# A change to a kernel

A Trainium2 kernel in raw Bass for eight cores. Each change is traced through the code before it is run; then its result is given, and at the end why.

## The inputs

From the reference program:

~~~python
D_MODEL = 1024
BATCH = 1
SEQ = 512
DEPTH = 1
SSD_EXPAND = 2
SSD_D_INNER = SSD_EXPAND * D_MODEL
SSD_HEAD_DIM = 64
SSD_HEADS = SSD_D_INNER // SSD_HEAD_DIM
SSD_GROUPS = 4
SSD_HEADS_PER_GROUP = SSD_HEADS // SSD_GROUPS
SSD_STATE = 128
SSD_CONV = 4
SSD_CHUNK = 128
SSD_BC = SSD_GROUPS * SSD_STATE
SSD_XBC = SSD_D_INNER + 2 * SSD_BC
SSD_IN = SSD_D_INNER + SSD_XBC + SSD_HEADS
SGU_WIDTH = D_MODEL
SGU_GROUPS = 8
SGU_GROUP_DIM = SGU_WIDTH // SGU_GROUPS
SGU_CHUNK = 128
SGU_IN = 2 * SGU_WIDTH
N_BRANCH = 2
GATE_IN = N_BRANCH * D_MODEL
IN_COLS = SSD_IN + SGU_IN + GATE_IN
MIX_WIDTH = SSD_D_INNER + SGU_WIDTH
D_FF = 2816
FFN_CONV = 3
NORM_EPS = 1e-6
LN_EPS = 1e-5
kernel_name = "hybrid_ssd_sgu_convffn_block"
~~~

The reference program's inputs, by name, type and shape, before any split over the cores:

~~~text
x: float32 [1, 512, 1024]
norm1_w: float32 [1, 1024]
w_in: float32 [1, 1024, 9248]
b_gate: float32 [1, 2048]
conv_a_w: float32 [1, 4, 3072]
conv_a_b: float32 [1, 3072]
dt_bias: float32 [1, 32]
a_log: float32 [1, 32]
d_skip: float32 [1, 32]
ssd_norm_w: float32 [1, 2048]
uv_b: float32 [1, 2048]
v_ln_w: float32 [1, 1024]
v_ln_b: float32 [1, 1024]
w_spatial: float32 [1, 8, 128, 128]
b_spatial: float32 [1, 8, 128]
w_branch: float32 [1, 3072, 1024]
w_out: float32 [1, 1024, 1024]
norm2_w: float32 [1, 1024]
w_up: float32 [1, 1024, 5632]
conv_f_w: float32 [1, 3, 5632]
conv_f_b: float32 [1, 5632]
w_down: float32 [1, 2816, 1024]
final_norm_w: float32 [1024]
~~~

## The kernel

This version passes the check below. Parts that the changes do not touch are left out, as marked.

~~~python
from contextlib import ExitStack
import numpy as np
import concourse.bass as bass
from concourse import mybir
F32 = mybir.dt.float32
F32R = mybir.dt.float32r
ALU = mybir.AluOpType
ACT = mybir.ActivationFunctionType
CORES = 8
P = 128
W = 512
D = 1024
S = 512
NT = S // P
KD = D // P
DI = 2048
NH, HD, NG = 32, 64, 4
HG = NH // NG
SG = 8
FF = 2816
KF = FF // P
CHUNK = 128
OWN = S // CORES
HALO = 2
ROWS = OWN + HALO
WIN = S - ROWS
CWIN = WIN - 4
VA, VB = S - P, S - P - 64
PT = NT - 1
WIN_AT = WIN - PT * P
NORM_EPS, LN_EPS = 1e-6, 1e-5
# ... lines 32 to 34 left out
C_CAW, C_CAB, C_N1, C_N2, C_SN, C_CFW, C_CFB = 0, 96, 120, 128, 136, 152, 284
NPAR = C_CFB + 44
U_B, U_C, U_X, U_Z = 0, 2, (4, 8, 12, 16), (6, 10, 14, 18)
U_V, U_U, U_GB, U_GA, U_PA, U_PB, U_WO, U_UP, U_DOWN = 20, 24, 28, 32, 36, 44, 48, 52, 74
FG = KF // 2
NU = U_DOWN + KF // 2
WARM_UP = 9
FIRST, SECOND = slice(0, 2 * W), slice(2 * W, 4 * W)
QUARTERS = slice(0, W), slice(W, 2 * W)
HALVED = NU - 2
POOL_SQUARES = 6
LOADS, HIGHS = 8, 4
NARROW = (["C"] + [f"z{j}" for j in range(NG)] + ["u0", "u1", "gb0", "gb1", "ga0", "ga1", "pa0", "pa1", "pb0", "pb1",
          "wo0", "wo1"] + [f"up{i}" for i in range(FG)])
ENDS = {"C": U_C + 1, "pa0": U_PA + 3, "pa1": U_PA + 7, "wo0": U_WO + 2, "wo1": U_WO + 3, "up0": U_UP + 2,
# ... lines 50 to 54 left out
JOBS = (["dt", "dtt", "ct"] + [f"bt{t}" for t in range(PT)] + ["sums"] + [f"seg{c}" for c in range(8)] + ["cb"])
for _j in range(NG):
    JOBS += [f"xt{_j}{t}" for t in range(NT)] + (["yt2"] if _j == 3 else [])
    JOBS += [f"st{_j}", f"yd{_j}", f"off{_j}"] + ([f"yt{_j}"] if _j != 2 else [])
JOBS += ["mix0", "mix1", "yb0", "yb1", "m0", "m1", "h0", "h1"] + [f"ut{i}" for i in range(FG)]
J = {name: n for n, name in enumerate(JOBS)}
class Steps:
    def __init__(self, eng, sem):
        self.eng, self.sem, self.k = eng, sem, 0
    def mark(self, ins):
        ins.then_inc(self.sem, 1)
        self.k += 1
        return self.k
    def wait(self, value):
        self.eng.wait_ge(self.sem, value)
    def link(self, ins):
        self.wait(self.mark(ins))
def build_program(nc):
    def given(name, shape):
        return nc.dram_tensor(name, shape, F32, kind="ExternalInput").ap()
# ... lines 75 to 86 left out
    out = nc.dram_tensor("out", (OWN, D), F32, kind="ExternalOutput").ap()
    with ExitStack() as ctx:
        def sb(name, shape, dt=F32):
            return ctx.enter_context(nc.sbuf_tensor(name, shape, dt))
        def sem(name):
            return ctx.enter_context(nc.semaphore(name))
        with nc.sbuf_tensor("raw", [P, LOADS, 4 * W], F32) as raw:
# ... lines 94 to 96 left out
        t1h = sb("t1h", [P, KD * S], F32R)
        t1l = sb("t1l", [P, KD * S], F32R)
        ident = sb("ident", [P, P])
        upto = sb("upto", [P, P])
        after = sb("after", [P, P])
        after_r = sb("after_r", [P, P], F32R)
        adt_h, adt_l = sb("adt_h", [P, NH], F32R), sb("adt_l", [P, NH], F32R)
        ones = sb("ones", [P, P])
        pick = sb("pick", [16, 8], F32R)
        par = sb("par", [P, NPAR])
        valid = sb("valid_sb", [P, NT + 1])
# ... lines 108 to 116 left out
        rsy = sb("rsy", [P, 8])
# ... lines 118 to 126 left out
        with nc.sbuf_tensor("vboth", [P, KD, P], F32R) as vboth:
# ... lines 128 to 131 left out
        cpre = sb("cpre", [P, NG, ROWS])
        with (nc.sbuf_tensor("ybh", [P, KD, ROWS], F32R) as ybh, nc.sbuf_tensor("ybl", [P, KD, ROWS], F32R) as ybl):
# ... lines 134 to 141 left out
        stage = sb("stage", [P, 4, ROWS])
# ... lines 143 to 162 left out
        flat_xw = xw[:, :, :].rearrange("p a n -> p (a n)")
# ... lines 164 to 170 left out
        kr = lambda t, o, n: t[:, o:o + n * ROWS].rearrange("p (k r) -> p k r", k=n)
        fdn = flat_xs[:, 0:KF * OWN].rearrange("p (k r) -> p k r", k=KF)
        mh, ml = kr(t1h, 0, KD), kr(t1l, 0, KD)
        o2 = KD * ROWS
        nh, nl = kr(t1h, o2, KD), kr(t1l, o2, KD)
        hh = va[0:ROWS, 0:D]
        down, down_low = va[0:OWN, 0:D], vb
        xres = lambda c: (xwin, state)[c][0:ROWS, :]
        mm_cols = mm[:, :, :].rearrange("p h r -> p (h r)")
        spare = D + SG * ROWS
        fnw = lambda c: mm_cols[0:ROWS, 0:W] if c else seg[0:ROWS, spare:spare + W]
        ups = flat_xw[0:ROWS, 0:2 * W].rearrange("p (a n) -> p a n", a=2)
        cv = seg[:, 0:8 * OWN].rearrange("p (b f n) -> p b f n", b=2, f=4)
        taps_up = seg[:, 12 * OWN:20 * OWN].rearrange("p (b f n) -> p b f n", b=2, f=4)
        th = lambda k, a, b: t1h[:, k * S + a:k * S + b]
        tl = lambda k, a, b: t1l[:, k * S + a:k * S + b]
        loaded_unit = lambda u: raw[:, u % LOADS, :]
        unit = lambda u: wlo[:, u % LOADS, :]
        high = lambda u: whi[:, u % HIGHS, :]
        wide = ctx.enter_context(nc.psum_tensor("wide", [P, 4, W], F32))
        narrow = ctx.enter_context(nc.psum_tensor("narrow", [P, 2, W], F32))
        aux = ctx.enter_context(nc.psum_tensor("aux", [P, 2, W], F32))
        ssq_bank = narrow[:, 0, 0:2 * NT].rearrange("p (t i) -> p t i", i=2)
        rb_bank = narrow[:, 1, :]
        bank = lambda job: aux[:, J[job] % 2, :]
        nbank = lambda g: narrow[0:ROWS, NARROW.index(g) % 2, :]
        loaded = [sem(f"loaded{i}") for i in range(LOADS)]
        quarter_in, half_in = ([sem(f"{part}_in{i}") for i in range(2)] for part in ("quarter", "half"))
        quarter_hi, quarter_lo = sem("quarter_hi"), sem("quarter_lo")
        hi_ready, lo_ready = sem("hi_ready"), sem("lo_ready")
        units_done = sem("units_done")
        wide_free = [sem(f"wide_free{i}") for i in range(4)]
        narrow_free = [sem(f"narrow_free{i}") for i in range(2)]
        aux_ready = sem("aux_ready")
# ... lines 205 to 222 left out
        y_ready, y_sq, ya_hi, ya_lo = sem("y_ready"), sem("y_sq"), sem("ya_hi"), sem("ya_lo")
        sp_ready, v_ready, yb_ready, yb_hi = sem("sp_ready"), sem("v_ready"), sem("yb_ready"), sem("yb_hi")
        m_done, m_hi = sem("m_done"), sem("m_hi")
        h_sq, hn_hi, hn_lo, r2_ready = sem("h_sq"), sem("hn_hi"), sem("hn_lo"), sem("r2_ready")
        f_conv, f_silu, f_prod = sem("f_conv"), sem("f_silu"), sem("f_prod")
        both_ready, vb_low, vb_sum = sem("both_ready"), sem("vb_low"), sem("vb_sum")
        down_done, down_moved = sem("down_done"), sem("down_moved")
# ... lines 230 to 232 left out
        def wait_lo(eng, u):
            eng.wait_ge(lo_ready, u + 1)
        def wait_bank(eng, job):
            eng.wait_ge(aux_ready, J[job] + 1)
        def wait_end(eng, group):
            eng.wait_ge(units_done, ENDS[group] + 1)
        free_bank = lambda job: aux_free[J[job] % 2]
        free_narrow = lambda g: narrow_free[NARROW.index(g) % 2]
        def wait_freed(eng, job):
            eng.wait_ge(free_bank(job), J[job] // 2 + 1)
        def wait_taken(eng, group):
            eng.wait_ge(free_narrow(group), NARROW.index(group) // 2 + 1)
        per_head = lambda ap, n: ap.unsqueeze(2).to_broadcast([n, HG, HD])
        by_head = lambda ap: ap.rearrange("p (h d) -> p h d", h=HG)
        by_row = lambda ap: ap[:, 0:4 * ROWS].rearrange("p (f r) -> p f r", f=4)
        block = ctx.enter_context(nc.Block())
        @block.sync
        def _(sp_eng):
            sp_eng.dma_start(par[:, :], chan).then_inc(par_in, 16)
            for u in range(NU):
                if u >= LOADS:
                    sp_eng.wait_ge(units_done, u - LOADS + 1)
                if u == 0:
                    for i, part in enumerate(QUARTERS):
                        sp_eng.dma_start(loaded_unit(0)[:, part], units[0, :, part]).then_inc(quarter_in[i], 16)
                        if i == 0:
                            sp_eng.dma_start(xk(0), x_cols[:, 0, :]).then_inc(x_in[0], 16)
                    sp_eng.dma_start(wdt, w_dt).then_inc(wdt_in, 16)
                    sp_eng.dma_start(xk(1), x_cols[:, 1, :]).then_inc(x_in[1], 16)
                    sp_eng.dma_start(loaded_unit(0)[:, SECOND], units[0, :, SECOND]).then_inc(loaded[0], 16)
                    for k in range(2, KD):
                        sp_eng.dma_start(xk(k), x_cols[:, k, :]).then_inc(x_in[k], 16)
                elif u >= HALVED:
                    sp_eng.dma_start(loaded_unit(u)[:, FIRST], units[u, :, FIRST]).then_inc(half_in[u - HALVED], 16)
                    sp_eng.dma_start(loaded_unit(u)[:, SECOND], units[u, :, SECOND]).then_inc(loaded[u % LOADS], 16)
                else:
                    sp_eng.dma_start(loaded_unit(u), units[u]).then_inc(loaded[u % LOADS], 16)
                if u == 1:
                    sp_eng.dma_start(valid[:, :], valid_in).then_inc(small_in, 16)
                    sp_eng.dma_start(heads[:, :, :].rearrange("p a n -> p (a n)"),
                                     heads_in.rearrange("a n -> (a n)").partition_broadcast(P)).then_inc(small_in, 16)
                    for r in range(2):
                        sp_eng.dma_start(bias2[8 * r:8 * r + 8, :], bias_in).then_inc(small_in, 16)
                    sp_eng.dma_start(sbias[:, :], sb_in).then_inc(small_in, 16)
            for c in range(2):
                sp_eng.wait_ge(final[c], 1)
            sp_eng.dma_start(out, down).then_inc(stored, 16)
            sp_eng.wait_ge(stored, 16)
        @block.gpsimd
        def _(pool):
            G = nc.gpsimd
            st = Steps(pool, pool_steps)
            n_root = [0]
            def root(dst, src, n):
                n_root[0] += 1
                pool.wait_ge(msq_ready, n_root[0])
                G.tensor_tensor(dst, src, minus_half[0:n, 0:dst.shape[1]], ALU.pow).then_inc(rst_ready, 1)
# ... lines 290 to 346 left out
            def gated(j):
                wait_freed(pool, f"yd{j}")
                wait_taken(pool, f"z{j}")
                G.tensor_tensor(zs[:, j % 3, :], yt[:, :], zs[:, j % 3, :], ALU.mult).then_inc(y_ready, 1)
# ... lines 351 to 367 left out
            root(rsy[0:ROWS, 3:4], msy[0:ROWS, 3:4], ROWS)
            def product(i):
                pool.wait_ge(f_silu, i + 1)
                G.tensor_tensor(fdn[:, 2 * i:2 * i + 2, :], cv[:, i % 2, 0:2, :], cv[:, i % 2, 2:4, :],
                                ALU.mult).then_inc(f_prod, 1)
            for i in range(2, FG):
                if i == 2:
                    product(0)
                product(i - 1)
            product(FG - 1)
            root(rsy[0:OWN, 4:5], msy[0:OWN, 4:5], OWN)
        @block.scalar
        def _(act):
            A = nc.scalar.activation
            nxt = [0]
            def hi_to(last):
                while nxt[0] <= min(last, U_DOWN - 1):
                    u = nxt[0]
                    if u >= HIGHS:
                        act.wait_ge(units_done, u - HIGHS + 1)
                    act.wait_ge(loaded[u % LOADS], 16 * (u // LOADS + 1))
                    part = slice(0, 4 * W) if u else SECOND
                    A(high(u)[:, part], loaded_unit(u)[:, part], ACT.Copy).then_inc(hi_ready, 1)
                    nxt[0] += 1
            col = lambda c: par[:, c:c + 1]
            def first_taps(u_end, tile):
                for f in range(4):
                    act.wait_ge(units_done, u_end + 1)
                    A(xs[:, f, :], wide[:, f, :], ACT.Identity, bias=col(C_CAB + tile + f),
                      scale=col(C_CAW + 72 + tile + f)).then_inc(first_tap, 1)
            def silus(n):
                for f in range(4):
                    act.wait_ge(conv_ready, 4 * n + f + 1)
                    A(xs[:, f, :], xs[:, f, :], ACT.Silu).then_inc(silu_ready, 1)
            def square(k):
                A(sq(k), xk(k), ACT.Square).then_inc(squares, 1)
            act.wait_ge(consts, 8)
            A(warm[:, :], minus_half[:, 0:1], ACT.Copy)
            def quarter(i):
                act.wait_ge(quarter_in[i], 16)
                A(high(0)[:, QUARTERS[i]], loaded_unit(0)[:, QUARTERS[i]], ACT.Copy).then_inc(quarter_hi, 1)
            quarter(0)
            act.wait_ge(par_in, 16)
            for k in range(KD):
                act.wait_ge(x_in[k], 16)
                A(th(k, 0, S), xk(k), ACT.Copy, scale=col(C_N1 + k)).then_inc(t1_hi, 1)
                if k == 0:
                    quarter(1)
                    act.wait_ge(wdt_in, 16)
                    A(wdts[:, :, 0:NH], wdt, ACT.Copy).then_inc(wdt_hi, 1)
                elif k <= POOL_SQUARES:
                    if k == 1:
# ... lines 420 to 424 left out
            act.wait_ge(consts, 12)
            A(after_r[:, :], after[:, :], ACT.Copy).then_inc(after_rounded, 1)
            A(pick[:, :], picked, ACT.Copy).then_inc(bias_hi, 1)
            A(bias_h.bitcast(F32R), bias2, ACT.Copy).then_inc(bias_hi, 1)
# ... lines 429 to 462 left out
            def decays(first):
                for c in range(first, first + 4):
                    wait_bank(act, f"seg{c}")
                    A(seg[:, c * 4 * ROWS:(c + 1) * 4 * ROWS], bank(f"seg{c}")[:, 0:4 * ROWS],
                      ACT.Exp).then_inc(free_bank(f"seg{c}"), 1)
# ... lines 468 to 474 left out
            def z_rows(j):
                wait_end(act, f"z{j}")
                if j == 3:
                    act.wait_ge(y_sq, 1)
                A(zs[:, j % 3, :], nbank(f"z{j}"), ACT.Silu).then_inc(free_narrow(f"z{j}"), 1)
            def window_x(j):
                wait_bank(act, f"xt{j}{PT}")
                if j:
                    wait_bank(act, f"yd{j - 1}")
                A(xwin[:, :], bank(f"xt{j}{PT}"), ACT.Copy).then_inc(free_bank(f"xt{j}{PT}"), 1)
            def keep_state(j):
                wait_bank(act, f"st{j}")
                if j:
                    wait_bank(act, f"off{j - 1}")
                A(state[:, :], bank(f"st{j}"), ACT.Copy).then_inc(free_bank(f"st{j}"), 1)
            def y_split(j):
                wait_freed(act, f"yt{j}")
                A(yah[:, 4 * j:4 * j + 4, :], stage[:, :, :], ACT.Copy).then_inc(ya_hi, 1)
                act.wait_ge(y_ready, j + 1)
                A(zs[:, j % 3, :], zs[:, j % 3, :], ACT.Square, accum_out=ssq[0:ROWS, j:j + 1]).then_inc(y_sq, 1)
            def v_rows(c):
                cut = slice(c * W, (c + 1) * W)
                act.wait_ge(units_done, U_V + 2 * c + 2)
                A(vb[:, cut], wide[64:P, 2 * c + 1, :], ACT.Copy).then_inc(vb_low, 1)
                A(va[:, cut], wide[:, 2 * c, :], GELU).then_inc(wide_free[2 * c], 1)
            def v_second(c):
                cut = slice(c * W, (c + 1) * W)
                act.wait_ge(vb_sum, c + 1)
                A(vb[:, cut], vb[:, cut], GELU).then_inc(wide_free[2 * c + 1], 1)
            GELU = ACT.Gelu_apprx_tanh
# ... lines 505 to 545 left out
            def u_rows(c):
                wait_end(act, f"u{c}")
                A(uu[:, c * W:(c + 1) * W], nbank(f"u{c}"), GELU).then_inc(free_narrow(f"u{c}"), 1)
            def gate_rows(name, dst, c):
                wait_end(act, f"{name}{c}")
                A(dst[:, c * W:(c + 1) * W], nbank(f"{name}{c}"),
                  ACT.Sigmoid).then_inc(free_narrow(f"{name}{c}"), 1)
            hi_to(ENDS["u0"] + 3)
            u_rows(0)
# ... lines 555 to 564 left out
            gate_rows("ga", ga, 1)
            def split_bank(job, dst, done):
                wait_bank(act, job)
                A(dst, by_row(bank(job)), ACT.Copy).then_inc(done, 1)
            hi_to(U_PA + 7)
            for c in range(2):
                split_bank(f"yb{c}", ybh[:, 4 * c:4 * c + 4, :], yb_hi)
            hi_to(U_PB + 4)
            split_bank("m0", mh[:, 0:4, :], m_hi)
            hi_to(U_WO + 3)
            split_bank("m1", mh[:, 4:8, :], m_hi)
            def split_h(c, buf):
                wait_freed(act, f"h{c}")
                A(nh[:, 4 * c:4 * c + 4, :], buf[:, :, :], ACT.Copy).then_inc(hn_hi, 1)
                if c:
                    act.wait_ge(h_sq, 1)
                A(sink, hh[:, c * W:(c + 1) * W], ACT.Square, accum_out=ssq[0:ROWS, 8 + c:9 + c]).then_inc(h_sq, 1)
            hi_to(ENDS["wo0"] + 4)
            split_h(0, stage)
            hi_to(ENDS["wo1"] + 4)
            split_h(1, cpre)
            def up_rows(i):
                wait_end(act, f"up{i}")
                if i >= 2:
                    wait_bank(act, f"ut{i - 2}")
                A(ups[:, i % 2, :], nbank(f"up{i}"), ACT.Copy,
                  scale=rsy[0:ROWS, 5:6]).then_inc(free_narrow(f"up{i}"), 1)
            def silu_up(i):
                act.wait_ge(f_conv, i + 1)
                A(cv[:, i % 2, 0:2, :], cv[:, i % 2, 0:2, :], ACT.Silu).then_inc(f_silu, 1)
            hi_to(ENDS["up0"] + 2)
            act.wait_ge(r2_ready, 1)
            for i in range(FG):
                e = ENDS[f"up{i}"]
                hi_to(e + 2)
                up_rows(i)
                if i == 2:
                    silu_up(0)
                if i >= 2:
                    hi_to(e + 3)
                    silu_up(i - 1)
            hi_to(U_DOWN + 5)
            silu_up(FG - 1)
            hi_to(NU - 1)
            for c in range(2):
                act.wait_ge(down_done, c + 1)
                A(down_low[:, c * W:(c + 1) * W], wide[OWN:2 * OWN, c, :], ACT.Copy).then_inc(down_moved, 1)
            for c in range(2):
                act.wait_ge(out_sum, c + 1)
                act.wait_ge(h_sq, 2 + c)
                A(sink[0:OWN, :], down[:, c * W:(c + 1) * W], ACT.Square,
                  accum_out=ssq[0:OWN, 10 + c:11 + c]).then_inc(h_sq, 1)
            act.wait_ge(rst_ready, 5)
            act.wait_ge(weighted, 2)
            A(down[:, W:D], fnw(1)[0:OWN, :], ACT.Copy, scale=rsy[0:OWN, 4:5]).then_inc(final[1], 1)
        @block.vector
        def _(dve):
            V = nc.vector
            st = Steps(dve, dve_steps)
            nxt = [0]
            def lo_to(last):
                while nxt[0] <= min(last, U_DOWN - 1):
                    u = nxt[0]
                    part = slice(0, 4 * W) if u else SECOND
                    dve.wait_ge(hi_ready, u + 1)
                    V.tensor_tensor(unit(u)[:, part], loaded_unit(u)[:, part], high(u)[:, part].bitcast(F32),
                                    ALU.subtract).then_inc(lo_ready, 1)
                    nxt[0] += 1
            col = lambda c: par[:, c:c + 1]
            cols = lambda c, n: par[:, c:c + 4].unsqueeze(2).to_broadcast([P, 4, n])
            all_tiles = lambda ap: ap.unsqueeze(1).to_broadcast([P, NT, NH])
            def add_square(k):
                dve.wait_ge(*((squares, k + 1) if k < POOL_SQUARES else (pool_squares, k - POOL_SQUARES + 1)))
                if k > 1:
                    st.wait(k - 1)
                assert st.mark(V.tensor_tensor(sq(0), sq(0), sq(k), ALU.add)) == k
            def quarter(i):
                dve.wait_ge(quarter_hi, i + 1)
                part = QUARTERS[i]
                V.tensor_tensor(unit(0)[:, part], loaded_unit(0)[:, part], high(0)[:, part].bitcast(F32),
                                ALU.subtract).then_inc(quarter_lo, 1)
            quarter(0)
            dve.wait_ge(par_in, 16)
            for k in range(KD):
                dve.wait_ge(t1_hi, k + 1)
                V.scalar_tensor_tensor(tl(k, 0, S), xk(k), col(C_N1 + k), th(k, 0, S).bitcast(F32), ALU.mult,
                                       ALU.subtract).then_inc(t1_lo, 1)
                if k == 0:
                    quarter(1)
                    dve.wait_ge(wdt_hi, 1)
                    V.tensor_tensor(wdts[:, :, NH:2 * NH], wdt, wdts[:, :, 0:NH].bitcast(F32),
                                    ALU.subtract).then_inc(wdt_lo, 1)
                if k > 1:
                    if k == 2:
# ... lines 659 to 673 left out
            def normed_low(k):
                dve.wait_ge(t1_hi, KD + k + 1)
                V.tensor_tensor(tl(k, 0, S), xk(k), th(k, 0, S).bitcast(F32), ALU.subtract).then_inc(t1_lo, 1)
# ... lines 677 to 761 left out
            def turned_y(j):
                wait_bank(dve, f"yt{j}")
                if j:
                    dve.wait_ge(ya_lo, j)
                V.tensor_tensor(stage[:, :, :], by_row(bank(f"yt{j}")), cols(C_SN + 4 * j, ROWS),
                                ALU.mult).then_inc(free_bank(f"yt{j}"), 1)
            def turned_y_low(j):
                dve.wait_ge(ya_hi, j + 1)
                V.tensor_tensor(yal[:, 4 * j:4 * j + 4, :], stage[:, :, :], yah[:, 4 * j:4 * j + 4, :].bitcast(F32),
                                ALU.subtract).then_inc(ya_lo, 1)
            def weighted_x(j):
                if j:
                    wait_bank(dve, f"st{j - 1}")
                for t in range(PT):
                    wait_bank(dve, f"xt{j}{t}")
                    V.tensor_tensor(by_head(xw[:, t, :]), by_head(bank(f"xt{j}{t}")),
                                    per_head(wgt[:, t, j * HG:(j + 1) * HG], P),
                                    ALU.mult).then_inc(free_bank(f"xt{j}{t}"), 1)
            def scan(j):
                wait_bank(dve, f"off{j}")
                if j:
                    dve.wait_ge(y_ready, j)
                V.tensor_tensor(by_head(yt[:, :]), by_head(bank(f"off{j}")[0:ROWS, :]),
                                per_head(er[0:ROWS, PT, j * HG:(j + 1) * HG], ROWS),
                                ALU.mult).then_inc(free_bank(f"off{j}"), 1)
                wait_freed(dve, f"off{j}")
                V.tensor_tensor(yt[:, :], yt[:, :], bank(f"yd{j}")[0:ROWS, :], ALU.add).then_inc(free_bank(f"yd{j}"), 1)
# ... lines 789 to 809 left out
            def v_add(c):
                cut = slice(c * W, (c + 1) * W)
                dve.wait_ge(vb_low, c + 1)
                V.tensor_tensor(vb[:, cut], wide[0:64, 2 * c + 1, :], vb[:, cut], ALU.add).then_inc(vb_sum, 1)
# ... lines 814 to 849 left out
            def mean_square(dst, a, b, n):
                total = ssq[0:dst.shape[0], 15:16]
                st.link(V.tensor_tensor(total, a, b, ALU.add))
                V.tensor_scalar(dst, total, 1.0 / n, NORM_EPS, ALU.mult, ALU.add).then_inc(msq_ready, 1)
# ... lines 854 to 856 left out
            def low_bank(job, done, n, dst, top):
                dve.wait_ge(done, n)
                V.tensor_tensor(dst, by_row(bank(job)), top.bitcast(F32), ALU.subtract).then_inc(free_bank(job), 1)
            lo_to(U_PA + 3)
            for c in range(2):
                wait_bank(dve, f"mix{c}")
                V.tensor_tensor(yb[:, c * W:(c + 1) * W].rearrange("p (g d) -> p g d", g=4),
                                bank(f"mix{c}")[0:ROWS, :].rearrange("p (g d) -> p g d", g=4),
                                sbias[:, 4 * c:4 * c + 4].unsqueeze(2).to_broadcast([ROWS, 4, P]),
                                ALU.add).then_inc(free_bank(f"mix{c}"), 1)
            dve.wait_ge(rst_ready, 3)
            def branch_a(c):
                lo_to(ENDS[f"pa{c}"] + 1)
                wait_end(dve, f"pa{c}")
                wait_taken(dve, f"ga{c}")
                cut = slice(c * W, (c + 1) * W)
                V.scalar_tensor_tensor(mg[:, cut], nbank(f"pa{c}"), rsy[0:ROWS, 0:1], ga[:, cut], ALU.mult,
                                       ALU.mult).then_inc(free_narrow(f"pa{c}"), 1)
            branch_a(0)
            lo_to(U_PA + 7)
# ... lines 877 to 879 left out
            for c in range(2):
# ... lines 881 to 883 left out
                wait_taken(dve, f"gb{c}")
                V.tensor_tensor(ptmp, nbank(f"pb{c}"), gb[:, cut], ALU.mult).then_inc(free_narrow(f"pb{c}"), 1)
                wait_taken(dve, f"pb{c}")
                wait_taken(dve, f"pa{c}")
# ... lines 888 to 895 left out
            def residual(c):
                wait_end(dve, f"wo{c}")
                V.tensor_tensor(hh[:, c * W:(c + 1) * W], nbank(f"wo{c}"), xres(c),
                                ALU.add).then_inc(free_narrow(f"wo{c}"), 1)
            def turned_h(c, buf):
                wait_bank(dve, f"h{c}")
                V.tensor_tensor(buf[:, :, :], by_row(bank(f"h{c}")), cols(C_N2 + 4 * c, ROWS),
                                ALU.mult).then_inc(free_bank(f"h{c}"), 1)
            def turned_h_low(c, buf):
                dve.wait_ge(hn_hi, c + 1)
                V.tensor_tensor(nl[:, 4 * c:4 * c + 4, :], buf[:, :, :], nh[:, 4 * c:4 * c + 4, :].bitcast(F32),
                                ALU.subtract).then_inc(hn_lo, 1)
            lo_to(ENDS["wo0"] + 2)
            residual(0)
            turned_h(0, stage)
            turned_h_low(0, stage)
            residual(1)
            lo_to(ENDS["wo1"] + 2)
            turned_h(1, cpre)
            turned_h_low(1, cpre)
            dve.wait_ge(h_sq, 2)
            mean_square(msy[0:ROWS, 3:4], ssq[0:ROWS, 8:9], ssq[0:ROWS, 9:10], D)
            lo_to(U_UP + 2)
            dve.wait_ge(rst_ready, 4)
            V.tensor_tensor(rsy[0:ROWS, 5:6], rsy[0:ROWS, 3:4], valid[0:ROWS, NT:NT + 1], ALU.mult).then_inc(r2_ready, 1)
            def conv_up(i):
                wait_bank(dve, f"ut{i}")
                if i >= 2:
                    dve.wait_ge(f_prod, i - 1)
                halves = lambda ap: ap.rearrange("p (a f) n -> p a f n", a=2)
                per_channel = lambda c: (par[:, c:c + 2 * KF].rearrange("p (a k) -> p a k", a=2)[:, :, 2 * i:2 * i + 2]
                                         .unsqueeze(3).to_broadcast([P, 2, 2, OWN]))
                src, dst = halves(by_row(bank(f"ut{i}"))), halves(cv[:, i % 2, :, :])
                near, far = halves(taps_up[:, 0, :, :]), halves(taps_up[:, 1, :, :])
                tap = lambda n, to: V.tensor_tensor(to, src[:, :, :, n:n + OWN], per_channel(C_CFW + 44 * n), ALU.mult)
                if i:
                    dve.wait_ge(f_conv, i)
                own, one = st.mark(tap(2, dst)), st.mark(tap(1, near))
                tap(0, far).then_inc(free_bank(f"ut{i}"), 1)
                st.wait(own)
                own = st.mark(V.tensor_tensor(dst, dst, per_channel(C_CFB), ALU.add))
                wait_freed(dve, f"ut{i}")
                st.wait(one)
                st.link(V.tensor_tensor(near, near, far, ALU.add))
                st.wait(own)
                V.tensor_tensor(dst, dst, near, ALU.add).then_inc(f_conv, 1)
            for i in range(2, FG):
                if i == 2:
                    lo_to(ENDS["up1"] + 2)
                    conv_up(0)
                lo_to(ENDS[f"up{i}"] + 1)
                conv_up(i - 1)
            lo_to(U_DOWN + 3)
            conv_up(FG - 1)
            lo_to(NU - 1)
            dve.wait_ge(fnw_in, 32)
            for c in range(2):
                cut = slice(c * W, (c + 1) * W)
                dve.wait_ge(down_moved, c + 1)
                V.tensor_tensor(down[:, cut], wide[0:OWN, c, :], down_low[:, cut], ALU.add).then_inc(out_sum, 1)
            for c in range(2):
                dve.wait_ge(out_sum, c + 1)
                V.tensor_tensor(fnw(c)[0:OWN, :], down[:, c * W:(c + 1) * W], fnw(c)[0:OWN, :],
                                ALU.mult).then_inc(weighted, 1)
            dve.wait_ge(h_sq, 4)
            mean_square(msy[0:OWN, 4:5], ssq[0:OWN, 10:11], ssq[0:OWN, 11:12], D)
            dve.wait_ge(weighted, 1)
            dve.wait_ge(rst_ready, 5)
            V.tensor_scalar(down[:, 0:W], fnw(0)[0:OWN, :], rsy[0:OWN, 4:5], None, ALU.mult).then_inc(final[0], 1)
        @block.tensor
        def _(pe):
            MM = nc.tensor.matmul
            turn = nc.tensor.transpose
            n_job = [0]
            def job(name):
                n = n_job[0]
                assert JOBS[n] == name, (JOBS[n], name)
                if n >= 2:
                    pe.wait_ge(aux_free[n % 2], n // 2)
                n_job[0] += 1
                return aux[:, n % 2, :]
            def weights(u, kk, w0, w1, of):
                return of(u)[:, kk * W + w0:kk * W + w1]
            def by_channels(u, half, use, between=lambda kk: None):
                if u:
                    wait_lo(pe, u)
# ... lines 982 to 1014 left out
            def open_narrow(name):
                n = NARROW.index(name)
                if n >= 2:
                    pe.wait_ge(narrow_free[n % 2], n // 2)
            win_h = lambda half: lambda kk: th(4 * half + kk, WIN, S)
            win_l = lambda half: lambda kk: tl(4 * half + kk, WIN, S)
            def window(name, u, half, biased=None, between=lambda kk: None):
                if half == 0:
                    open_narrow(name)
                by_places(u, [(nbank(name), win_h(half), win_l(half))], half == 0, half == 1,
                          biased if half == 0 else None, between)
            part = lambda t, q: lambda kk: t[:, 4 * q + kk, :]
            def deep(name, u, q, n, ah, al, between=lambda kk: None):
                if q == 0:
                    open_narrow(name)
                by_places(u, [(nbank(name), part(ah, q), part(al, q))], q == 0, q == n - 1, None, between)
# ... lines 1031 to 1035 left out
                def between(kk):
                    k = 4 * half + kk
                    if k == 0:
                        pe.wait_ge(wdt_lo, 1)
                    for i, a in enumerate((th, tl)):
                        ins = MM(b_dt[0:2 * NH, :], wdts[:, k, :], a(k, 0, S), start=k == 0 and i == 0,
                                 stop=k == KD - 1 and i == 1)
                    ins.then_inc(slice_used if k < KD - 1 else aux_ready, 1)
                    if k == 3:
                        pe.wait_ge(dve_steps, KD - 1)
                        for t in range(NT):
                            ins = MM(ssq_bank[:, t, :], sq(0)[:, t * P:(t + 1) * P], ones[:, 0:2], start=True,
                                     stop=True)
                        ins.then_inc(ssq_ready, 1)
                    if k == 4:
                        pe.wait_ge(diag_ready, NT)
                        MM(rb_bank, ones[:, :], diag[:, :], start=True, stop=True).then_inc(rb_ready, 1)
# ... lines 1053 to 1065 left out
            def c_places(kk):
                if kk == 3:
                    b = job("ct")
                    wait_taken(pe, "C")
                    for f in range(4):
                        ins = turn(b[:, f * (S - CWIN):(f + 1) * (S - CWIN)], crow[:, f * P:(f + 1) * P],
                                   ident[0:S - CWIN, 0:S - CWIN])
                    ins.then_inc(aux_ready, 1)
            def b_places(t):
                if t == PT:
                    return
                if t == 0:
                    pe.wait_ge(silu_ready, 4)
                b = job(f"bt{t}")
                for g in range(NG):
                    ins = turn(b[:, g * P:(g + 1) * P], xs[:, g, t * P:(t + 1) * P], ident[:, :])
                ins.then_inc(aux_ready, 1)
# ... lines 1083 to 1092 left out
            def segments(c):
                b = job(f"seg{c}")
                pe.wait_ge(after_rounded, 1)
                pe.wait_ge(vseg_ready, 2 * c + 2)
                for part in (yah, yal):
                    ins = MM(b[:, 0:4 * ROWS], after_r[:, :], vseg(part, c).rearrange("p a r -> p (a r)"),
                             start=part is yah, stop=part is yal)
                ins.then_inc(aux_ready, 1)
            window("z0", U_Z[0], 0)
            window("z0", U_Z[0] + 1, 1, None, segments)
            def places(j):
                def between(t):
                    if t == 0:
                        pe.wait_ge(silu_ready, 4 * (j + 2))
                    b = job(f"xt{j}{t}")
                    for f in range(4):
                        ins = turn(b[:, f * P:(f + 1) * P], xs[:, f, t * P:(t + 1) * P], ident[:, :])
                    ins.then_inc(aux_ready, 1)
                return between
# ... lines 1112 to 1127 left out
            def from_state(j):
                b = job(f"off{j}")
                wait_freed(pe, f"st{j}")
                MM(b[0:ROWS, :], cwin[:, j, :], state[:, :], start=True, stop=True).then_inc(aux_ready, 1)
            def turn_rows(name, src, c, ready, n):
                b = job(name)
                pe.wait_ge(ready, n)
                for f in range(4):
                    ins = turn(b[:, f * ROWS:(f + 1) * ROWS], src[0:ROWS, c * W + f * P:c * W + (f + 1) * P],
                               ident[0:ROWS, 0:ROWS])
                ins.then_inc(aux_ready, 1)
            def before(j):
                def between(kk):
                    if j == 1:
                        segments(4 + kk)
                        if kk == 3:
                            b = job("cb")
                            pe.wait_ge(cwin_ready, 1)
                            pe.wait_ge(bwin_ready, 1)
                            for g in range(NG):
                                ins = MM(b[:, g * ROWS:(g + 1) * ROWS], bwin[:, g, :], cwin[:, g, :], start=True, stop=True)
                            ins.then_inc(aux_ready, 1)
                    elif kk == 0:
                        from_state(j - 2)
                    elif kk == 3 and j < NG:
                        turn_rows(f"yt{j - 2}", zs[:, (j - 2) % 3, :], 0, y_ready, j - 1)
# ... lines 1154 to 1205 left out
            def mix():
                pe.wait_ge(sp_ready, 1)
                pe.wait_ge(v_ready, 2)
                for c in range(2):
                    b = job(f"mix{c}")
                    for g in range(4 * c, 4 * c + 4):
                        cut = b[0:ROWS, (g % 4) * P:(g % 4 + 1) * P]
                        MM(cut, sp[:, g, :], va[:, g * P:(g + 1) * P], start=True, stop=False)
                        ins = MM(cut, sp2[:, g, :], vb[:, g * P:(g + 1) * P], start=False, stop=True)
                    ins.then_inc(aux_ready, 1)
            pe.wait_ge(ya_lo, NG)
            for c in range(2):
# ... lines 1218 to 1224 left out
            for c in range(2):
                for q in range(2):
                    wait_freed(pe, f"yb{q}")
                    deep(f"pb{c}", U_PB + 2 * c + q, q, 2, ybh, ybl)
                    if (c, q) == (1, 0):
                        turn_rows("m0", mg, 0, m_done, 1)
            wait_freed(pe, "m0")
            deep("wo0", U_WO, 0, 2, mh, ml)
            turn_rows("m1", mg, 1, m_done, 2)
            deep("wo1", U_WO + 1, 0, 2, mh, ml)
            wait_freed(pe, "m1")
            deep("wo0", U_WO + 2, 1, 2, mh, ml)
            def turn_h(c):
                n = NARROW.index(f"wo{c}")
                return lambda kk: turn_rows(f"h{c}", hh, c, narrow_free[n % 2], n // 2 + 1) if kk == 1 else None
            deep("wo1", U_WO + 3, 1, 2, mh, ml, turn_h(0))
            pe.wait_ge(hn_lo, 1)
            deep("up0", U_UP, 0, 2, nh, nl, turn_h(1))
            deep("up1", U_UP + 1, 0, 2, nh, nl)
            pe.wait_ge(hn_lo, 2)
            deep("up0", U_UP + 2, 1, 2, nh, nl)
            deep("up1", U_UP + 3, 1, 2, nh, nl)
            def turn_up(i):
                turn_rows(f"ut{i}", ups[:, i % 2, :], 0, free_narrow(f"up{i}"), NARROW.index(f"up{i}") // 2 + 1)
            turn_up(0)
            for i in range(2, FG):
                deep(f"up{i}", U_UP + 2 * i, 0, 2, nh, nl)
                turn_up(i - 1)
                deep(f"up{i}", U_UP + 2 * i + 1, 1, 2, nh, nl)
            for d in range(KF // 2):
                u = U_DOWN + d
                last = d == KF // 2 - 1
# ... lines 1257 to 1259 left out
                if u < HALVED:
                    pe.wait_ge(loaded[u % LOADS], 16 * (u // LOADS + 1))
                pe.wait_ge(f_prod, d + 1)
                for c in range(2):
                    if u >= HALVED:
                        if c == 0:
                            pe.wait_ge(half_in[u - HALVED], 16)
                        else:
                            pe.wait_ge(loaded[u % LOADS], 16 * (u // LOADS + 1))
                    for kk in range(2):
                        ins = MM(wide[kk * OWN:(kk + 1) * OWN, c, :], fdn[:, 2 * d + kk, :],
# ... lines 1271 to 1275 left out
                        ins.then_inc(down_done, 1)
                if not last:
                    ins.then_inc(units_done, 1)
                if d == 0:
                    turn_up(FG - 1)
            assert n_job[0] == len(JOBS)
def lay_units(w_in, w_branch, w_out, w_up, w_down):
    units = np.empty((NU, P, 4, W), np.float32)
    def quad(u, w, k0, cols):
        units[u] = w[k0 * P:(k0 + 4) * P, cols].reshape(4, P, W).transpose(1, 0, 2)
    def group(u, w, c0, depth=2):
        for q in range(depth):
            quad(u + q, w, 4 * q, slice(c0, c0 + W))
    group(U_B, w_in, B0)
    group(U_C, w_in, C0)
    for j in range(NG):
        group(U_X[j], w_in, X0 + j * W)
        group(U_Z[j], w_in, Z0 + j * W)
    for c in range(2):
        for u, c0 in ((U_V, V0), (U_U, U0), (U_GB, GB0), (U_GA, GA0)):
            group(u + 2 * c, w_in, c0 + c * W)
        group(U_PB + 2 * c, w_branch[DI:], c * W)
        group(U_PA + 4 * c, w_branch[:DI], c * W, 4)
        for q in range(2):
            quad(U_WO + 2 * q + c, w_out, 4 * q, slice(c * W, (c + 1) * W))
    for i in range(FG):
        cols = np.r_[2 * i * P:(2 * i + 2) * P, FF + 2 * i * P:FF + (2 * i + 2) * P]
        for q in range(2):
            quad(U_UP + 2 * q + i if i < 2 else U_UP + 2 * i + q, w_up, 4 * q, cols)
    for d in range(KF // 2):
        units[U_DOWN + d] = w_down[2 * d * P:(2 * d + 2) * P].reshape(2, P, 2, W).transpose(1, 2, 0, 3).reshape(P, 4, W)
    return units.reshape(NU, P, 4 * W)
# ... lines 1308 to 1331 left out
        valid = np.zeros((P, NT + 1), np.float32)
# ... lines 1333 to 1355 left out
~~~

## The check

Each version is built for the chip and then run in the instruction-level simulator with its race detector on. The run must end, and the outputs must be finite and agree with the reference within bounds. A version can fail by a data race, a semaphore race, a deadlock, NaN or inf, wrong values, a read of memory that it has not written, or a refusal by the build. The simulator fills memory that was never written with NaN and refuses most reads of bytes that still belong to an earlier tile.

## Change 1, to the kernel above

~~~diff
--- before.py
+++ after.py
@@ -56,7 +56,7 @@
 for _j in range(NG):
     JOBS += [f"xt{_j}{t}" for t in range(NT)] + (["yt2"] if _j == 3 else [])
     JOBS += [f"st{_j}", f"yd{_j}", f"off{_j}"] + ([f"yt{_j}"] if _j != 2 else [])
-JOBS += ["mix0", "mix1", "yb0", "yb1", "m0", "m1", "h0", "h1"] + [f"ut{i}" for i in range(FG)]
+JOBS += ["mix0", "mix1", "yb0", "yb1", "m0", "m1", "h0", "h1", "rows2"]
 J = {name: n for n, name in enumerate(JOBS)}
 class Steps:
     def __init__(self, eng, sem):
@@ -171,15 +171,16 @@
         kr = lambda t, o, n: t[:, o:o + n * ROWS].rearrange("p (k r) -> p k r", k=n)
         fdn = flat_xs[:, 0:KF * OWN].rearrange("p (k r) -> p k r", k=KF)
         mh, ml = kr(t1h, 0, KD), kr(t1l, 0, KD)
-        o2 = KD * ROWS
-        nh, nl = kr(t1h, o2, KD), kr(t1l, o2, KD)
+        n2 = lambda k: (stage, cpre)[k // 4][:, k % 4, :]
         hh = va[0:ROWS, 0:D]
         down, down_low = va[0:OWN, 0:D], vb
         xres = lambda c: (xwin, state)[c][0:ROWS, :]
         mm_cols = mm[:, :, :].rearrange("p h r -> p (h r)")
         spare = D + SG * ROWS
         fnw = lambda c: mm_cols[0:ROWS, 0:W] if c else seg[0:ROWS, spare:spare + W]
-        ups = flat_xw[0:ROWS, 0:2 * W].rearrange("p (a n) -> p a n", a=2)
+        scaled = flat_xw[:, 0:2 * 4 * ROWS].rearrange("p (b f r) -> p b f r", b=2, f=4)
+        row_scale = flat_xw[:, 2 * 4 * ROWS:2 * 4 * ROWS + ROWS]
+        row_diag = flat_xw[0:ROWS, 2 * 4 * ROWS + ROWS:2 * 4 * ROWS + 2 * ROWS]
         cv = seg[:, 0:8 * OWN].rearrange("p (b f n) -> p b f n", b=2, f=4)
         taps_up = seg[:, 12 * OWN:20 * OWN].rearrange("p (b f n) -> p b f n", b=2, f=4)
         th = lambda k, a, b: t1h[:, k * S + a:k * S + b]
@@ -194,6 +195,7 @@
         rb_bank = narrow[:, 1, :]
         bank = lambda job: aux[:, J[job] % 2, :]
         nbank = lambda g: narrow[0:ROWS, NARROW.index(g) % 2, :]
+        up_bank = lambda i: narrow[:, NARROW.index(f"up{i}") % 2, :]
         loaded = [sem(f"loaded{i}") for i in range(LOADS)]
         quarter_in, half_in = ([sem(f"{part}_in{i}") for i in range(2)] for part in ("quarter", "half"))
         quarter_hi, quarter_lo = sem("quarter_hi"), sem("quarter_lo")
@@ -223,7 +225,7 @@
         y_ready, y_sq, ya_hi, ya_lo = sem("y_ready"), sem("y_sq"), sem("ya_hi"), sem("ya_lo")
         sp_ready, v_ready, yb_ready, yb_hi = sem("sp_ready"), sem("v_ready"), sem("yb_ready"), sem("yb_hi")
         m_done, m_hi = sem("m_done"), sem("m_hi")
-        h_sq, hn_hi, hn_lo, r2_ready = sem("h_sq"), sem("hn_hi"), sem("hn_lo"), sem("r2_ready")
+        h_sq, r2_ready, rows_ready = sem("h_sq"), sem("r2_ready"), sem("rows_ready")
         f_conv, f_silu, f_prod = sem("f_conv"), sem("f_silu"), sem("f_prod")
         both_ready, vb_low, vb_sum = sem("both_ready"), sem("vb_low"), sem("vb_sum")
         down_done, down_moved = sem("down_done"), sem("down_moved")
@@ -370,18 +372,15 @@
                 pool.wait_ge(f_silu, i + 1)
                 G.tensor_tensor(fdn[:, 2 * i:2 * i + 2, :], cv[:, i % 2, 0:2, :], cv[:, i % 2, 2:4, :],
                                 ALU.mult).then_inc(f_prod, 1)
-            for i in range(2, FG):
-                if i == 2:
-                    product(0)
-                product(i - 1)
-            product(FG - 1)
+            for i in range(FG):
+                product(i)
             root(rsy[0:OWN, 4:5], msy[0:OWN, 4:5], OWN)
         @block.scalar
         def _(act):
             A = nc.scalar.activation
             nxt = [0]
             def hi_to(last):
-                while nxt[0] <= min(last, U_DOWN - 1):
+                while nxt[0] <= min(last, U_UP - 1):
                     u = nxt[0]
                     if u >= HIGHS:
                         act.wait_ge(units_done, u - HIGHS + 1)
@@ -573,39 +572,20 @@
             split_bank("m0", mh[:, 0:4, :], m_hi)
             hi_to(U_WO + 3)
             split_bank("m1", mh[:, 4:8, :], m_hi)
-            def split_h(c, buf):
-                wait_freed(act, f"h{c}")
-                A(nh[:, 4 * c:4 * c + 4, :], buf[:, :, :], ACT.Copy).then_inc(hn_hi, 1)
+            def square_h(c):
+                act.wait_ge(narrow_free[NARROW.index(f"wo{c}") % 2], NARROW.index(f"wo{c}") // 2 + 1)
                 if c:
                     act.wait_ge(h_sq, 1)
                 A(sink, hh[:, c * W:(c + 1) * W], ACT.Square, accum_out=ssq[0:ROWS, 8 + c:9 + c]).then_inc(h_sq, 1)
-            hi_to(ENDS["wo0"] + 4)
-            split_h(0, stage)
-            hi_to(ENDS["wo1"] + 4)
-            split_h(1, cpre)
-            def up_rows(i):
-                wait_end(act, f"up{i}")
-                if i >= 2:
-                    wait_bank(act, f"ut{i - 2}")
-                A(ups[:, i % 2, :], nbank(f"up{i}"), ACT.Copy,
-                  scale=rsy[0:ROWS, 5:6]).then_inc(free_narrow(f"up{i}"), 1)
+            square_h(0)
+            square_h(1)
+            wait_bank(act, "rows2")
+            A(row_scale, bank("rows2")[:, 0:ROWS], ACT.Copy).then_inc(rows_ready, 1)
             def silu_up(i):
                 act.wait_ge(f_conv, i + 1)
                 A(cv[:, i % 2, 0:2, :], cv[:, i % 2, 0:2, :], ACT.Silu).then_inc(f_silu, 1)
-            hi_to(ENDS["up0"] + 2)
-            act.wait_ge(r2_ready, 1)
             for i in range(FG):
-                e = ENDS[f"up{i}"]
-                hi_to(e + 2)
-                up_rows(i)
-                if i == 2:
-                    silu_up(0)
-                if i >= 2:
-                    hi_to(e + 3)
-                    silu_up(i - 1)
-            hi_to(U_DOWN + 5)
-            silu_up(FG - 1)
-            hi_to(NU - 1)
+                silu_up(i)
             for c in range(2):
                 act.wait_ge(down_done, c + 1)
                 A(down_low[:, c * W:(c + 1) * W], wide[OWN:2 * OWN, c, :], ACT.Copy).then_inc(down_moved, 1)
@@ -623,7 +603,7 @@
             st = Steps(dve, dve_steps)
             nxt = [0]
             def lo_to(last):
-                while nxt[0] <= min(last, U_DOWN - 1):
+                while nxt[0] <= min(last, U_UP - 1):
                     u = nxt[0]
                     part = slice(0, 4 * W) if u else SECOND
                     dve.wait_ge(hi_ready, u + 1)
@@ -897,57 +877,48 @@
                 wait_end(dve, f"wo{c}")
                 V.tensor_tensor(hh[:, c * W:(c + 1) * W], nbank(f"wo{c}"), xres(c),
                                 ALU.add).then_inc(free_narrow(f"wo{c}"), 1)
-            def turned_h(c, buf):
+            def turned_h(c):
                 wait_bank(dve, f"h{c}")
-                V.tensor_tensor(buf[:, :, :], by_row(bank(f"h{c}")), cols(C_N2 + 4 * c, ROWS),
+                V.tensor_tensor((stage, cpre)[c][:, :, :], by_row(bank(f"h{c}")), cols(C_N2 + 4 * c, ROWS),
                                 ALU.mult).then_inc(free_bank(f"h{c}"), 1)
-            def turned_h_low(c, buf):
-                dve.wait_ge(hn_hi, c + 1)
-                V.tensor_tensor(nl[:, 4 * c:4 * c + 4, :], buf[:, :, :], nh[:, 4 * c:4 * c + 4, :].bitcast(F32),
-                                ALU.subtract).then_inc(hn_lo, 1)
-            lo_to(ENDS["wo0"] + 2)
+            lo_to(U_UP - 1)
             residual(0)
-            turned_h(0, stage)
-            turned_h_low(0, stage)
+            turned_h(0)
             residual(1)
-            lo_to(ENDS["wo1"] + 2)
-            turned_h(1, cpre)
-            turned_h_low(1, cpre)
+            turned_h(1)
             dve.wait_ge(h_sq, 2)
             mean_square(msy[0:ROWS, 3:4], ssq[0:ROWS, 8:9], ssq[0:ROWS, 9:10], D)
-            lo_to(U_UP + 2)
             dve.wait_ge(rst_ready, 4)
-            V.tensor_tensor(rsy[0:ROWS, 5:6], rsy[0:ROWS, 3:4], valid[0:ROWS, NT:NT + 1], ALU.mult).then_inc(r2_ready, 1)
+            st.link(V.tensor_tensor(rsy[0:ROWS, 5:6], rsy[0:ROWS, 3:4], valid[0:ROWS, NT:NT + 1], ALU.mult))
+            V.tensor_scalar(row_diag, ident[0:ROWS, 0:ROWS], rsy[0:ROWS, 5:6], None, ALU.mult).then_inc(r2_ready, 1)
+            dve.wait_ge(rows_ready, 1)
             def conv_up(i):
-                wait_bank(dve, f"ut{i}")
                 if i >= 2:
                     dve.wait_ge(f_prod, i - 1)
                 halves = lambda ap: ap.rearrange("p (a f) n -> p a f n", a=2)
                 per_channel = lambda c: (par[:, c:c + 2 * KF].rearrange("p (a k) -> p a k", a=2)[:, :, 2 * i:2 * i + 2]
                                          .unsqueeze(3).to_broadcast([P, 2, 2, OWN]))
-                src, dst = halves(by_row(bank(f"ut{i}"))), halves(cv[:, i % 2, :, :])
+                wait_end(dve, f"up{i}")
+                rows = scaled[:, i % 2, :, :]
+                V.tensor_tensor(rows, by_row(up_bank(i)), row_scale.unsqueeze(1).to_broadcast([P, 4, ROWS]),
+                                ALU.mult).then_inc(free_narrow(f"up{i}"), 1)
+                wait_taken(dve, f"up{i}")
+                src, dst = halves(rows), halves(cv[:, i % 2, :, :])
                 near, far = halves(taps_up[:, 0, :, :]), halves(taps_up[:, 1, :, :])
                 tap = lambda n, to: V.tensor_tensor(to, src[:, :, :, n:n + OWN], per_channel(C_CFW + 44 * n), ALU.mult)
                 if i:
                     dve.wait_ge(f_conv, i)
                 own, one = st.mark(tap(2, dst)), st.mark(tap(1, near))
-                tap(0, far).then_inc(free_bank(f"ut{i}"), 1)
+                two = st.mark(tap(0, far))
                 st.wait(own)
                 own = st.mark(V.tensor_tensor(dst, dst, per_channel(C_CFB), ALU.add))
-                wait_freed(dve, f"ut{i}")
+                st.wait(two)
                 st.wait(one)
                 st.link(V.tensor_tensor(near, near, far, ALU.add))
                 st.wait(own)
                 V.tensor_tensor(dst, dst, near, ALU.add).then_inc(f_conv, 1)
-            for i in range(2, FG):
-                if i == 2:
-                    lo_to(ENDS["up1"] + 2)
-                    conv_up(0)
-                lo_to(ENDS[f"up{i}"] + 1)
-                conv_up(i - 1)
-            lo_to(U_DOWN + 3)
-            conv_up(FG - 1)
-            lo_to(NU - 1)
+            for i in range(FG):
+                conv_up(i)
             dve.wait_ge(fnw_in, 32)
             for c in range(2):
                 cut = slice(c * W, (c + 1) * W)
@@ -1238,19 +1209,32 @@
                 n = NARROW.index(f"wo{c}")
                 return lambda kk: turn_rows(f"h{c}", hh, c, narrow_free[n % 2], n // 2 + 1) if kk == 1 else None
             deep("wo1", U_WO + 3, 1, 2, mh, ml, turn_h(0))
-            pe.wait_ge(hn_lo, 1)
-            deep("up0", U_UP, 0, 2, nh, nl, turn_h(1))
-            deep("up1", U_UP + 1, 0, 2, nh, nl)
-            pe.wait_ge(hn_lo, 2)
-            deep("up0", U_UP + 2, 1, 2, nh, nl)
-            deep("up1", U_UP + 3, 1, 2, nh, nl)
-            def turn_up(i):
-                turn_rows(f"ut{i}", ups[:, i % 2, :], 0, free_narrow(f"up{i}"), NARROW.index(f"up{i}") // 2 + 1)
-            turn_up(0)
+            def up_unit(i, u, half, between=lambda kk: None):
+                name = f"up{i}"
+                if half == 0:
+                    open_narrow(name)
+                pe.wait_ge(loaded[u % LOADS], 16 * (u // LOADS + 1))
+                wait_freed(pe, f"h{half}")
+                for kk in range(4):
+                    for f in range(4):
+                        for t in range(2):
+                            ins = MM(up_bank(i)[t * 64:(t + 1) * 64, f * ROWS:(f + 1) * ROWS],
+                                     weights(u, kk, f * P + t * 64, f * P + (t + 1) * 64, loaded_unit),
+                                     n2(4 * half + kk), start=half == 0 and kk == 0 and f == 0,
+                                     stop=half == 1 and kk == 3 and f == 3)
+                    if kk == 3:
+                        ins.then_inc(units_done, 1)
+                    between(kk)
+            up_unit(0, U_UP, 0, turn_h(1))
+            up_unit(1, U_UP + 1, 0)
+            up_unit(0, U_UP + 2, 1)
+            b = job("rows2")
+            pe.wait_ge(r2_ready, 1)
+            MM(b[:, 0:ROWS], ones[0:ROWS, :], row_diag, start=True, stop=True).then_inc(aux_ready, 1)
+            up_unit(1, U_UP + 3, 1)
             for i in range(2, FG):
-                deep(f"up{i}", U_UP + 2 * i, 0, 2, nh, nl)
-                turn_up(i - 1)
-                deep(f"up{i}", U_UP + 2 * i + 1, 1, 2, nh, nl)
+                up_unit(i, U_UP + 2 * i, 0)
+                up_unit(i, U_UP + 2 * i + 1, 1)
             for d in range(KF // 2):
                 u = U_DOWN + d
                 last = d == KF // 2 - 1
@@ -1276,8 +1260,6 @@
                         ins.then_inc(down_done, 1)
                 if not last:
                     ins.then_inc(units_done, 1)
-                if d == 0:
-                    turn_up(FG - 1)
             assert n_job[0] == len(JOBS)
 def lay_units(w_in, w_branch, w_out, w_up, w_down):
     units = np.empty((NU, P, 4, W), np.float32)
~~~

### Trace

1. The diff in order.
 - `JOBS`: `ut{i}` leaves, `rows2` enters after `h1`.
 - Views: `nh`, `nl` and `ups` leave. `n2` (over `stage`, `cpre`), `scaled`, `row_scale`, `row_diag` (over `flat_xw`) and `up_bank` (128 partitions of `narrow`) enter.
 - Semaphores: `hn_hi`, `hn_lo` leave; `rows_ready` enters.
 - Pool: the product loop is flat.
 - ACT: `hi_to` stops at `U_UP - 1`; `square_h`, the `row_scale` copy and a flat `silu_up` loop.
 - DVE: `lo_to` stops at 51; `turned_h` without lows; `row_diag`; `conv_up` scales from PSUM into `scaled`.
 - PE: `up_unit` with fp32 weights from `raw`, `rows2`, no `turn_up`.

2. Job order. PE calls `h0` inside wo1's second half at kk 1, `h1` inside `up_unit(0, U_UP, 0, turn_h(1))` at kk 1, then `rows2`. That equals the list, so the asserts in `job` and at the end hold. `rows2` shares its aux bank with `h0`; `job` waits for `aux_free[n % 2] >= n // 2`, which includes the increment by `turned_h(0)`. No later job needs `rows2` freed.

3. Narrow slots. Counting `NARROW`: wo0 = 15, wo1 = 16, up0 = 17, up1 = 18, up2 = 19, up10 = 27. up0 takes bank 1 and waits for 17 // 2 = 8, the eight odd groups 1 to 15, the last freed by `residual(0)`. up1 takes bank 0 and waits for 9, through wo1. up2 takes bank 1 and waits for 9, which the scaling multiply of `conv_up(0)` supplies. up10 waits for 13 on bank 1: groups 1 to 25, up8 last. Each group is freed once. While DVE reads up0 in bank 1, PE runs unit 55 in bank 0, so no bank is shared.

4. Can the accumulation in `up_unit` lose sums? `start=half == 0 and kk == 0 and f == 0` is true for t = 0 (partitions 0 to 63) and t = 1 (64 to 127). The Trainium skill's PSUM page says that such a matmul clears the written bits of the whole bank on the quadrants it writes only. So t = 0 clears quadrants 0 and 1, t = 1 clears 2 and 3, each before any f = 1 write there. For f = 1, 2, 3 at kk 0 the bits are clear and the write overwrites; from kk 1 on they are set and it adds. Columns 66f to 66f+65 are disjoint and end at 264, below 512. The page names this as a working idiom, and says the last flag has no effect on hardware, so on the chip `stop` on f = 3 alone does no harm. Half 1 of up0 (unit 54) comes after up1's half 0 in the other bank, which does not clear bank 1.

5. Operand shapes. Stationary `weights(u, kk, f*P + t*64, ...)` is [128, 64] fp32, moving `n2(4*half + kk)` is [128, 66] fp32, output [64, 66] at partition 0 or 64. The down product already writes at partition 64 with 64 rows. In `lay_units`, column block f of an up unit is channel block 2i+f for f < 2 and the second-half blocks after, the order that `turn_rows` gave before. Units 52, 53, 54, 55 match `U_UP + 2*q + i`.

6. Do the raw weights still stand when PE reads them? For u = 52 PE waits `loaded[4] >= 16*7`; the seventh load of slot 4 is units 4, 12, ..., 52. `lo_to` and `hi_to` stop at 51, so nothing rewrites the slot if `wlo` shares the bytes of `raw`. SP reloads the slot for unit 60 after `units_done >= 53`, incremented by unit 52's last matmul. PE completes matmuls in order, so that covers them all. For u = 73: slot 1, count 160, ten loads. It holds.

7. A cycle among the waits? DVE runs `lo_to(51)` before `residual(0)`. ACT's high of 51 needs units_done 48, reached after pb. `residual(0)` needs 51, from unit 50, whose low is ready. wo1's half 1 turns h0 after `residual(0)`. Unit 52 waits `wait_freed(pe, "h0")`, given by `turned_h(0)`, then at kk 1 waits for `residual(1)`, which needs units_done 52 from unit 51, already done. Unit 54 waits for h1 freed. `rows2` waits for `r2_ready`: DVE needs h_sq 2, and ACT's two squares wait only for the residuals and, the second, for the first; then msq 4, Pool's root, rst_ready 4. ACT then copies, `rows_ready` reaches 1, DVE enters `conv_up(0)`. Units 52 to 54 need none of it. No cycle.

8. `stage` and `cpre`: written by `turned_h`, read by PE after `wait_freed`, never written again. `square_h` waits for `narrow_free` at 8 on bank 1 or 9 on bank 0, which is completion of the write of `hh`. `sink` is now written a little earlier; its placement is left out and is not guessed at.

9. The scale. `rsy` column 5 is linked before `row_diag` reads it. `ones[0:66, :]` against `row_diag` [66, 66] gives out[m, n] = scale[n] on 128 partitions. ACT copies columns 0 to 65, after `aux_ready`. In `flat_xw`: 0 to 527 `scaled`, 528 to 593 `row_scale`, 594 to 659 `row_diag`; disjoint, inside `xw`, in which `weighted_x` writes three time blocks of 512. The old `ups` lay in columns 0 to 1023 of 66 partitions; other partitions held only `xw`, by the printed lines.

10. `conv_up` by hand. i = 0: wait units_done 55, multiply PSUM by SBUF (one PSUM input), wait narrow_free[1] 9, taps. `two` replaces the bank-freed wait before `near + far`. i = 1 writes `scaled` slot 1. i = 2 writes slot 0; its readers were the taps of i = 0, all waited through `own`, `one`, `two`. `cv` slot 0 waits `f_prod >= 1`; `near` and `far` had their reader linked; `f_conv >= 2` covers the last add. i = 10: units_done for its end, f_prod 9. Same pattern.

11. The tail. Pool's products 0 to 10 follow f_silu 1 to 11, and PE's down waits f_prod d+1. `down` overwrites `hh`; DVE waited h_sq 2, and PE's turns precede `down_done`. Lines 1257 to 1259 and 1271 to 1275 are left out.

12. Weighing. No printed line gives a fault. The riskiest new access is the fp32 read of `raw` by PE; the wait on `loaded` and the stop of `lo_to` at 51 close it. Next is the single start per bank, closed by the quadrant rule. Left open are the placement of `sink` and the check's view of unstopped column groups. The forecast is a pass.

Verdict before the run: it passes the check (chance of passing: 82 in 100).

### Result

The version passed the check. It also gave the right result on a Trainium2 chip.

## Why change 1 passed

A near version deadlocked:

~~~text
DeadlockException: Deadlock detected!
simulate(): machine quiescent with 29 timeline(s) still parked — deadlock:
  core 0 I-1407: parked on SemWait { wait: SyncWait { sync_type: semaphore, id: 187, ant_name: Some("rows_ready"), wait_mode: sem_ge_imm, wait_value: Some(1), wait_reg: None }, receive_overhead_ns: 11 }
  core 0 I-188: parked on SemWait { wait: SyncWait { sync_type: semaphore, id: 116, ant_name: Some("units_done"), wait_mode: sem_ge_imm, wait_value: Some(56), wait_reg: None }, receive_overhead_ns: 0 }
[cut]
~~~

From that version to this one:

~~~diff
--- before.py
+++ after.py
@@ -226,5 +226,5 @@
         sp_ready, v_ready, yb_ready, yb_hi = sem("sp_ready"), sem("v_ready"), sem("yb_ready"), sem("yb_hi")
         m_done, m_hi = sem("m_done"), sem("m_hi")
-        h_sq, n2_ready, r2_ready, rows_ready = sem("h_sq"), sem("n2_ready"), sem("r2_ready"), sem("rows_ready")
+        h_sq, r2_ready, rows_ready = sem("h_sq"), sem("r2_ready"), sem("rows_ready")
         f_conv, f_silu, f_prod = sem("f_conv"), sem("f_silu"), sem("f_prod")
         both_ready, vb_low, vb_sum = sem("both_ready"), sem("vb_low"), sem("vb_sum")
@@ -881,5 +881,5 @@
                 wait_bank(dve, f"h{c}")
                 V.tensor_tensor((stage, cpre)[c][:, :, :], by_row(bank(f"h{c}")), cols(C_N2 + 4 * c, ROWS),
-                                ALU.mult).then_inc(n2_ready, 1)
+                                ALU.mult).then_inc(free_bank(f"h{c}"), 1)
             lo_to(U_UP - 1)
             residual(0)
@@ -1215,5 +1215,5 @@
                     open_narrow(name)
                 pe.wait_ge(loaded[u % LOADS], 16 * (u // LOADS + 1))
-                pe.wait_ge(n2_ready, half + 1)
+                wait_freed(pe, f"h{half}")
                 for kk in range(4):
                     for f in range(4):
~~~

The weakest place is the reuse of an aux bank by the new job `rows2`. It follows `h0` and `h1`, so it takes `h0`'s bank, and `job` makes PE wait for `aux_free[n % 2] >= n // 2`. That count includes the release of `h0`. In this version `turned_h(c)` supplies it with `.then_inc(free_bank(f"h{c}"), 1)`, and `up_unit` waits for the same count through `wait_freed(pe, f"h{half}")`.

In the near version the same multiply incremented `n2_ready`, and PE waited on `n2_ready`. The up units could start, but nothing released `h0`'s bank. PE finished units 52, 53 and 54, which brings `units_done` to 55, then likely stopped inside `job("rows2")`; the cut message does not print that wait.

The printed waits fit. DVE is parked on `rows_ready` at 1, which ACT gives only after `rows2` completes. `units_done` at 56 is likely SP waiting to load unit 63, which needs unit 55, issued after `rows2`.

The rule comes from the code: each job must raise its bank's free count once before the job two places later can open. The message shows what happens when it does not.

The trace in hindsight. The forecast was right. Step 2 decided it: it names that `rows2` shares its aux bank with `h0` and that the wait includes the increment by `turned_h(0)`, which is exactly the increment the near version lacked. Step 7 follows the same chain to `rows_ready`.



Step 8 left the placement of `sink` open, step 9 sized `xw` without its declaration, step 10 took the last group's end from `ENDS` lines left out, and step 11 met left-out lines. The clean run settles these for the simulator, as well as the check's view of the column groups. The correct chip result is separate evidence for the quadrant rule of step 4.

To carry over. When a job is added to a rotating bank list, or a consumer's increment moves to another semaphore, check that the job two places earlier still raises the free count that the new job's opening wait requires.
